# A change to a kernel

A Trainium2 kernel in raw Bass. Each change is traced through the code before it is run; then its result is given, and at the end why.

## The inputs

From the reference program:

~~~python
D_MODEL = 1024
BATCH = 1
SEQ = 256
DEPTH = 1
CHUNK = 64
N_MOD = 6
EPS = 1e-6
M_HEADS = 4
M_QK_DIM = 128
M_V_DIM = 256
M_QK_WIDTH = M_HEADS * M_QK_DIM
M_V_WIDTH = M_HEADS * M_V_DIM
CONV_WIDTH = 4
A_HEADS = 8
Q_LORA = 384
KV_LORA = 256
QK_NOPE = 128
QK_ROPE = 64
V_HEAD = 128
A_V_WIDTH = A_HEADS * V_HEAD
ROPE_THETA = 10000.0
Q_BLOCK = 128
N_BRANCHES = 2
IN_SIZES = (M_QK_WIDTH, M_QK_WIDTH, M_V_WIDTH, M_V_WIDTH, M_HEADS, M_HEADS,
            Q_LORA, KV_LORA, QK_ROPE, N_BRANCHES * D_MODEL)
D_IN = sum(IN_SIZES)
IN_SPLIT_POINTS = tuple(sum(IN_SIZES[:i + 1]) for i in range(len(IN_SIZES) - 1))
N_GROUPS = 4
EXPERTS_PER_GROUP = 8
N_EXPERTS = N_GROUPS * EXPERTS_PER_GROUP
TOP_K = 2
D_EXPERT = 256
MOE_BLOCK = 128
HEAD_DIM = 64
BLOCK_Q = 128
RMS_EPS = 1e-6
NEG_INF = -1e30
TINY = 1e-30
FOX_HEADS = 4
FORGET_BIAS_INIT = 3.0
DIL_WINDOWS = (128, 512, 2048)
DIL_RATES = (1, 4, 16)
DIL_HEADS_PER_GROUP = 2
NSA_HEADS = 6
NSA_KV_GROUPS = 2
NSA_SEL_TOPK = 8
def setup_inputs(seed=0):
    out = dict(first_inputs(seed))
    for name, value in second_inputs(seed + 1).items():
        if name != "x":
            out[name + "_2"] = value
    return out
def setup_inputs(seed=0):
    import zlib
    import numpy as np
    out = dict(_drawn_inputs(seed))
    spreads = {}
    factors = {'mod_b': 3.111,
     'norm1_g': 8.0,
     'conv_b': 8.0,
     'igate_b': 8.0,
     'fgate_b': 6.259,
     'q_norm_g': 8.0,
     'kv_norm_g': 8.0,
     'norm2_g': 5.02,
     'b_group': 8.0,
     'b_router': 8.0,
     'norm1_g_2': 6.038,
     'cmp_pe_2': 8.0,
     'norm2_g_2': 3.609,
     'conv_b_2': 5.184,
     'final_g_2': 2.786}
    for name, (base, spread) in spreads.items():
        noise = np.random.default_rng([zlib.crc32(name.encode()), seed]).standard_normal(out[name].shape)
        drawn = base * np.exp(spread * noise) if base else spread * noise
        out[name] = __import__('jax').numpy.asarray(drawn.astype(out[name].dtype))
    for name, factor in factors.items():
        out[name] = (out[name] * factor).astype(out[name].dtype)
    return out
~~~

## The kernel

This version passes the check below. Parts that the changes do not touch are left out, as marked.

~~~python
from contextlib import ExitStack
import numpy as np
import concourse.bass as bass
from concourse import mybir
F32 = mybir.dt.float32
F32R = mybir.dt.float32r
BF16 = mybir.dt.bfloat16
ALU = mybir.AluOpType
ACT = mybir.ActivationFunctionType
AX = mybir.AxisListType
GELU = 0.7978845608028654
P = 128
RAW = 648
T, D = 256, 1024
NT, KD = T // P, D // P
EPS = 1e-6
NEG = -1e30
TINY = 1e-30
MH, MQK, MV = 4, 128, 256
AH, QL, KVL, NOPE, ROPE, VH = 8, 384, 256, 128, 64, 128
CONV = 4
NG, EG, NE, DE = 4, 8, 32, 256
HD = 64
FOXH, DILH, NSAH, KVG = 4, 6, 6, 2
DILW, DILR = (128, 512, 2048), (1, 4, 16)
CB, CS, CH = 32, 16, 256
NC = (T - CB) // CS + 1
DFF, FB = 2816, 2816 // 128
FP = FB // 2
SPAN = P + T
# ... lines 31 to 51 left out
    at, out = 0, {}
# ... lines 53 to 56 left out
CONST, NCONST = columns([
# ... lines 58 to 63 left out
VEC, NVEC = columns([
# ... lines 65 to 67 left out
ROW, NROW = columns([("gate1", D), ("gate2", D), ("final1", D), ("final2", D), ("brouter", NG + NE),
# ... lines 69 to 83 left out
class Chain:
    def __init__(self, eng, sem):
        self.eng, self.sem, self.n, self.loop = eng, sem, 0, None
    def __call__(self, ins):
        self.n += 1
        ins.then_inc(self.sem, 1)
        self.eng.wait_ge(self.sem, self.n if self.loop is None else self.loop + self.n)
    def later(self, ins):
        self.n += 1
        ins.then_inc(self.sem, 1)
    def start(self, i, per):
        self.loop, self.per = i * per, per
    def end(self, trips):
# ... lines 97 to 109 stand in the diff
    with ExitStack() as ctx:
        def sb(name, *shape, dt=F32):
            return ctx.enter_context(nc.sbuf_tensor(name, [P, *shape], dt))
        def here():
            return -(-nc.sbuf_base // 32) * 32
# ... lines 115 to 135 left out
        small = sb("small", 512)
        att_at = here()
        att = sb("att", 2, 3, SPAN)
        pT_at = here()
        pT = sb("pT", 3, SPAN)
# ... lines 141 to 143 left out
        def const(name, a=0, b=None):
            lo, hi = CONST[name]
            return cst[:, lo + a:(hi if b is None else lo + b)]
        def v(name, a=0, b=None):
            lo, hi = VEC[name]
            return vec[:, lo + a:(hi if b is None else lo + b)]
        def row(name, a=0, b=None):
            lo, hi = ROW[name]
            return rows[0:1, lo + a:(hi if b is None else lo + b)].partition_broadcast(P)
        ident = const("ident")
# ... lines 154 to 187 left out
        raw = dflat[:, 0:NT * RAW].rearrange("p (t n) -> p t n", t=NT)
# ... lines 189 to 248 left out
        fmT = part("fmT", 0, 17, T)
        kvflat = part("kvc", after("fmT"), CB * KVG * NC + 2)
        kvc = kvflat[:, 0:CB * KVG * NC].rearrange("p (i j n) -> p i j n", i=2, j=CB // 2)
        tv = part("tv", after("kvc"), NT, 512)
        tvb = part("tvb", after("tv"), NT, 384)
        gc = part("gc", after("tvb"), NT, 3 * NSAH)
# ... lines 255 to 257 left out
        vc = part("vc", after("kcT"), KVG, HD)
        pcm = part("pcm", after("vc"), NT * NSAH, NC)
        fox = part("fox", after("pcm"), 4, T)
        gel = part("gel", after("fox"), 4, 2, 2 * KVG * NC)
        bias2 = part("bias2", after("gel"), NROW - ROW["b2v"][0])
        yT2 = hflat.rearrange("p (c n) -> p c n", c=8)
        pcT = part("pcT", after("bias2"), NSAH, T)
# ... lines 265 to 300 left out
        sel = at("sel", att_at + 4 * 1024, 2, NT, 2 * P, dt=F32R)
# ... lines 302 to 316 left out
        ps = ctx.enter_context(nc.psum_tensor("ps", [P, 8, 512], F32))
        s_vec, s_const, s_table, s_x, s_brow, s_final, s_bias2, s_out = (
            sem(n) for n in ("s_vec", "s_const", "s_table", "s_x", "s_brow", "s_final", "s_bias2", "s_out"))
        s_ring = [sem("s_ring0"), sem("s_ring1")]
# ... lines 321 to 330 left out
        s_grp, s_gv, s_ga = sem("s_grp"), sem("s_gv"), sem("s_ga")
# ... lines 332 to 336 left out
        s_sc, s_sfree, s_nm, s_exp, s_p, s_pt, s_pTc, s_pv, s_y = (
            sem(n) for n in ("s_sc", "s_sfree", "s_nm", "s_exp", "s_p", "s_pt", "s_pTc", "s_pv", "s_y"))
# ... lines 339 to 352 left out
        s_qh, s_ql, s_qu = sem("s_qh"), sem("s_ql"), sem("s_qu")
# ... lines 354 to 363 left out
        ALL = LOADS + LOADS2
        NL = {name: n for n, (name, _, _) in enumerate(ALL)}
# ... lines 366 to 378 left out
        GROUPS = [("misc0", "a"), ("misc1", "a"), ("ckv", "a"), ("kr", "v"), ("qk0", "v"), ("qk1", "v"), ("qk2", "v"),
# ... lines 380 to 388 left out
        GI = {name: n for n, (name, _) in enumerate(GROUPS)}
        SPLIT = [("cq", ("misc0", "misc1")), ("ckr", ("ckv", "kr")), ("qk0", ("qk0", "qk1")), ("qk1", ("qk2", "qk3"))]
# ... lines 391 to 398 left out
        LI = {name: n for n, (name, _) in enumerate(SPLIT)}
        LG, LH = LI["g0"], LI["h0"]
        def quarter(name, q, kind):
            _, c, n = ALL[NL[name]]
            if kind == "high":
                return (wh1 if LI[name] < L2 else wh2)[:, q, 0:2 * n]
            return (wl if kind == "low" else ring)[:, NL[name] % 2, 1024 * q:1024 * q + 2 * n]
# ... lines 406 to 415 left out
        HM = 4
# ... lines 417 to 422 left out
        def emptied(eng, n):
            who = GROUPS[n][1]
            count = sum(1 for g in GROUPS[:n + 1] if g[1] == who)
            eng.wait_ge(s_ga if who == "a" else s_gv, count)
# ... lines 427 to 581 left out
        def _(pe):
# ... lines 583 to 668 left out
            def split_quarter(n, q):
                load, groups = SPLIT[n]
                pe.wait_ge(s_ql, 4 * n + q + 1)
                if n == 0:
                    pe.wait_ge(s_hTv, max(q + 1, 2))
                if n == L2:
                    pe.wait_ge(s_hTv, 8 + 2 * (q + 1))
                if load in ("out0", "wo0"):
                    pe.wait_ge(s_ml, (4 if load == "out0" else 8) + q + 1)
                for name in groups:
                    if q == 0 and name in GI:
                        group_start(name)
                    for p, (out, operands) in enumerate(outputs_of(name)):
                        for c in (2 * q, 2 * q + 1):
                            for k, (i, j) in enumerate(((0, 0), (0, 1), (1, 0))):
                                x, y = operands(c)
                                mm = pe.matmul(out, x[i], y[j], start=(p, c, k) == (0, 0, 0),
                                               stop=(c, k) == (KD - 1, 2), skip_group_check=True)
                    if q == 3:
                        mm.then_inc(USED[load][0], 1)
                if q < 3:
                    mm.then_inc(s_qu, 1)
# ... lines 691 to 802 left out
            def attention(todo, set0, unit0, out0, scores, value, outputs, finished, fill):
# ... lines 804 to 809 left out
                for u in range(len(todo) + 1):
                    if u < len(todo):
                        kind, heads = todo[u]
                        for g, h in enumerate(heads):
                            s = at[u] + g
                            if s - set0 >= 2:
                                pe.wait_ge(s_sfree, s - 1)
                            scores(ps[:, s % 2, 0:SPAN], kind, h).then_inc(s_sc, 1)
                    if u < 1:
                        fill(u)
                    if u >= 1:
                        kind, heads = todo[u - 1]
                        pe.wait_ge(s_p, unit0 + u)
                        for g, h in enumerate(heads):
                            s = at[u - 1] + g
                            if s - set0 >= 2:
                                pe.wait_ge(s_pTc, s - 1)
                            src = att[:, (unit0 + u - 1) % 2, g, :]
                            b = ps[:, 3 + s % 2, :]
                            pe.transpose(b[:, 0:P], src[:, 0:P], ident)
                            pe.transpose(b[:, P:T], src[:, P:T], ident)
                            pe.transpose(b[:, T:SPAN], src[:, T:SPAN], ident).then_inc(s_pt, 1)
                        if u < len(todo):
                            fill(u)
                        for g, h in enumerate(heads):
                            s = at[u - 1] + g
                            pe.wait_ge(s_pTc, s + 1)
                            lo, hi = outputs(kind, h)
                            first, last = finished(kind)
# ... lines 839 to 849 stand in the diff
                            if last:
                                o += 1
            def scores1(b, kind, h):
                r = (h % 2) * ROPE
                for lo, q0, n in ((0, 0, P), (P, P, T)):
                    pe.matmul(b[:, lo:lo + n], qnT[:, h, q0:q0 + P], knT[:, h, 0:n], start=True, stop=False)
                    mm = pe.matmul(b[:, lo:lo + n], qrT[r:r + ROPE, h // 2, q0:q0 + P], krT[r:r + ROPE, 0:n],
# ... lines 857 to 860 left out
            emptied(pe, GI["g1"])
            attention(UNITS1, 0, 0, 0, scores1,
# ... lines 863 to 866 left out
            pe.wait_ge(s_sfree, AH)
            pe.wait_ge(s_pTc, AH)
# ... lines 869 to 875 left out
            pe.wait_ge(s_y, AH)
            pe.wait_ge(s_ya, AH)
# ... lines 878 to 921 left out
            for t in range(NT):
                pe.wait_ge(s_hnh, t + 1)
                for n in range(2):
                    pe.matmul(ps[:, 2 * t + n, :], ident, hn[:, t, n * 512:(n + 1) * 512], start=True, stop=False,
                              skip_group_check=True)
            for t in range(NT):
                pe.wait_ge(s_hnh, NT + t + 1)
                for n in range(2):
                    pe.matmul(ps[:, 2 * t + n, :], minus, hnh[:, t, n * 512:(n + 1) * 512], start=False, stop=True,
                              skip_group_check=True).then_inc(s_diff, 1)
            def prod(out, w, x, start, stop, skip=False):
                for n, (a, b) in enumerate(((0, 0), (0, 1), (1, 0))):
                    mm = pe.matmul(out, w[a], x[b], start=start and n == 0, stop=stop and n == 2,
                                   skip_group_check=skip)
# ... lines 936 to 1206 left out
            for t in range(NT):
                for h in range(NSAH):
                    g, r = h // 3, h % 3
                    q = fmT[g * HD:(g + 1) * HD, 10 + r, t * P:(t + 1) * P]
                    at = (3 * t + r) * NC
                    mm = pe.matmul(ps[:, 3 + g, at:at + NC], q, kcT[g * HD:(g + 1) * HD, 0:NC], start=True, stop=True)
            mm.then_inc(s_cs, 1)
            split_quarter(LH + 1, 2)
            split_quarter(LH + 1, 3)
            pe.wait_ge(s_cp, 1)
            for h in range(NSAH):
                for t in range(NT):
                    at = (h % 2) * T + t * P
                    mm = pe.transpose(ps[0:NC, 5 + h // 2, at:at + P], pcm[:, t * NSAH + h, :], ident)
            mm.then_inc(s_cpt, 1)
# ... lines 1222 to 1256 stand in the diff
                    w = wtile(f"{br}{half}")
                    for t in range(NT):
                        if i == 2:
                            pe.wait_ge(s_gv, VGROUPS + 2 * half + t + 1)
                        mm = token(ps[:, 4 * (i % 2) + 2 * half + t, :], t, w, 0, 512, yT2[:, c0:c0 + nk, :], nk
                                   ).then_inc(s_br, 1)
            turn_merged(1)
            split_load("wo0")
            split_load("wo1")
            open_sums()
# ... lines 1267 to 1271 left out
        def _(act):
# ... lines 1273 to 1275 left out
            def row_squares():
                for t in range(NT):
                    link(nc.scalar.activation(hn[:, t, :], xs[:, t, :], ACT.Square,
                                              accum_out=small[:, 16 + t:17 + t]))
# ... lines 1280 to 1283 left out
            def first_columns(half):
                act.wait_ge(s_mev, half + 1)
                for c in range(4 * half, 4 * half + 4):
                    if c % 2 == 0:
                        act.wait_ge(s_tr, c // 2 + 1)
                    ins = nc.scalar.activation(hTh1[:, c, :], ps[:, c // 2, (c % 2) * T:(c % 2 + 1) * T], ACT.Identity,
                                               scale=modT[:, 32 + c:33 + c], bias=modT[:, c:c + 1])
                    if c % 2:
                        ins.then_inc(s_hTa, 1)
# ... lines 1293 to 1298 left out
            def weights_high(n, quarters=(0, 1, 2, 3)):
                name = SPLIT[n][0]
                for q in quarters:
                    quarter_landed(act, name, q)
                    if n:
                        quarter_used(act, n - 1, q)
                    nc.scalar.activation(quarter(name, q, "high"), quarter(name, q, "raw"), ACT.Copy).then_inc(s_qh, 1)
# ... lines 1306 to 1313 left out
            for t in range(NT):
                grouped(act, f"misc{t}")
                nc.scalar.copy(raw[:, t, 0:392], bank(f"misc{t}")[:, 0:392]).then_inc(s_ga, 1)
# ... lines 1317 to 1319 left out
            for t in range(NT):
                ins = nc.scalar.copy(raw[:, t, 392:RAW], bank("ckv")[:, t * KVL:(t + 1) * KVL])
            ins.then_inc(s_ga, 1)
            weights_high(LI["qk0"], (3,))
            act.wait_ge(s_ga, 3)
            for t in range(NT):
                link(nc.scalar.activation(att[:, 0, 0, :], raw[:, t, 0:QL], ACT.Square,
                                          accum_out=small[:, 20 + t:21 + t]))
                link(nc.scalar.activation(att[:, 0, 0, 0:KVL], raw[:, t, 392:RAW], ACT.Square,
                                          accum_out=small[:, 22 + t:23 + t]))
# ... lines 1330 to 1337 left out
            def values_out(i):
                grouped(act, f"v{i}")
                src = bank(f"v{i}").rearrange("p (h d) -> p h d", h=2)
                nc.scalar.copy(vaug[:, i % 2, 2 * (i // 2):2 * (i // 2) + 2, 0:MV], src).then_inc(s_ga, 1)
# ... lines 1342 to 1412 left out
            def attention(todo, set0, unit0, out0, scale, dest, last_of, fill):
                def columns(u, at):
                    for g, h in enumerate(todo[u][1]):
                        s = at[u] + g
                        act.wait_ge(s_pt, s + 1)
                        if s >= 3:
                            act.wait_ge(s_pv, s - 2)
                        nc.scalar.copy(pT[:, s % 3, :], ps[:, 3 + s % 2, 0:SPAN]).then_inc(s_pTc, 1)
                n, at = set0, []
                for _, heads in todo:
                    at.append(n)
                    n += len(heads)
                o = out0
                for u in range(len(todo) + 1):
                    wide = max(len(heads) for _, heads in todo[max(u - 1, 0):u + 1]) == 3
                    if wide and u >= 1:
                        columns(u - 1, at)
                    if u < len(todo):
                        kind, heads = todo[u]
                        ui = unit0 + u
                        g = len(heads)
                        act.wait_ge(s_nm, ui + 1)
                        a = att[:, ui % 2, 0:g, :]
                        sm = small[:, 32 + 8 * (ui % 2):40 + 8 * (ui % 2)]
                        nc.scalar.activation(a[:, :, 0:P], a[:, :, 0:P], ACT.Exp, scale=scale, bias=sm[:, 0:1],
                                             accum_out=sm[:, 2:3])
                        nc.scalar.activation(a[:, :, P:SPAN], a[:, :, P:SPAN], ACT.Exp, scale=scale, bias=sm[:, 1:2],
                                             accum_out=sm[:, 3:4]).then_inc(s_exp, 1)
                    if u >= 1:
                        kind, heads = todo[u - 1]
                        if not wide:
                            columns(u - 1, at)
                        if u == len(todo):
                            fill(u)
                        if last_of(kind):
                            for g, h in enumerate(heads):
                                act.wait_ge(s_pv, at[u - 1] + g + 1)
                                d, lo, hi = dest(kind, h)
                                nc.scalar.copy(d, ps[lo:hi, 6 + o % 2, 0:T]).then_inc(s_y, 1)
                                o += 1
                    if u < len(todo):
                        fill(u)
# ... lines 1455 to 1513 left out
            def selected(g, b):
                act.wait_ge(s_stw, g + 1)
                nc.scalar.copy(selT[:, (g // 2) % 2, g % 2, :], ps[:, b, 0:T]).then_inc(s_stc, 1)
# ... lines 1517 to 1528 left out
            for o, g in enumerate(ORDER):
# ... lines 1530 to 1548 left out
                nc.scalar.copy(aT[:, :, :], ps[:, b, 0:T].rearrange("p (f n) -> p f n", f=2)).then_inc(s_atc, 1)
# ... lines 1550 to 1571 left out
            def sums_square(t, scale=1.0):
                nc.scalar.activation(xs[:, t, :].rearrange("p (a n) -> p a n", a=2), ps[:, 2 * t:2 * t + 2, :],
                                     ACT.Square, scale=scale, accum_out=small[:, 16 + t:17 + t]).then_inc(s_ss, 1)
# ... lines 1575 to 1586 left out
            def keys_out(name, c0, n):
                grouped(act, name)
                for j in range(n):
                    ins = nc.scalar.activation(fmT[:, c0 + j, :], bank(name)[:, j * T:(j + 1) * T], ACT.Identity,
                                               bias=v("b2f", c0 + j, c0 + j + 1))
                ins.then_inc(s_ga, 1)
            for n in range(L2, LH):
# ... lines 1594 to 1598 left out
                if SPLIT[n][0] == "kk":
                    act.wait_ge(s_lf, 2)
                    link(nc.scalar.activation(fox[0:FOXH, 1, :], fox[0:FOXH, 1, :], ACT.Exp, scale=-1.0))
                    nc.scalar.activation(fox[0:FOXH, 2, :], fox[0:FOXH, 1, :], ACT.Ln, bias=1.0).then_inc(s_le, 1)
            nc.scalar.activation(gc, gc, ACT.Tanh, scale=0.5).then_inc(s_gct, 1)
            for i in range(2):
                act.wait_ge(s_hid, i + 1)
                nc.scalar.copy(hidp[:, i, :], ps[:, 4 + i, 0:CH]).then_inc(s_hth, 1)
            act.wait_ge(s_hu, 1)
            nc.scalar.activation(gel[:, 3], gel[:, 2], ACT.Tanh, scale=GELU).then_inc(s_hth, 1)
            def gate_tanh2(i):
                act.wait_ge(s_gv, VGROUPS - 12 + i + 1)
                sl = g2[:, i % 2, 512 * (i // 2):512 * (i // 2 + 1)]
                nc.scalar.activation(sl, sl, ACT.Tanh, scale=0.5).then_inc(s_ggu, 1)
            weights_high(LH + 1)
            gate_tanh2(0)
            gate_tanh2(1)
            weights_high(LH + 2, (0, 1))
            act.wait_ge(s_ce, 1)
            nc.scalar.activation(pcm, pcm, ACT.Exp).then_inc(s_cx, 1)
            weights_high(LH + 2, (2, 3))
            act.wait_ge(s_cpt, 1)
            for i in range(3):
                nc.scalar.copy(pcT[0:NC, 2 * i:2 * i + 2, :], ps[0:NC, 5 + i, :].rearrange("p (a b) -> p a b", a=2)
# ... lines 1623 to 1644 stand in the diff
            high(0, 0, 0, 0, n1, 0)
            part_squares(0, 4)
            part_squares(1, 4)
            columns_high(3, 4, v("g4"), hTs[:, 0])
            high(1, 0, 0, 0, n1, 0)
# ... lines 1650 to 1660 left out
        def _(pool):
            link = Chain(pool, c_pool)
            pool.wait_ge(s_zero, 1)
            def power(dst, src, n, ready, count, done):
                pool.wait_ge(ready, count)
                nc.gpsimd.tensor_tensor(dst, src, small[:, 496:496 + n], ALU.pow).then_inc(done, 1)
            power(small[:, 18:20], small[:, 18:20], 2, s_ms, 1, s_rstd)
            def weights_low(first, last):
                for n in range(first, last):
                    name = SPLIT[n][0]
                    for q in range(4):
                        pool.wait_ge(s_qh, 4 * n + q + 1)
                        nc.gpsimd.tensor_tensor(quarter(name, q, "low"), quarter(name, q, "raw"),
                                                quarter(name, q, "high"), ALU.subtract).then_inc(s_ql, 1)
# ... lines 1675 to 1677 left out
            def output_parts(h):
                pool.wait_ge(s_y, h + 1)
                link(nc.gpsimd.tensor_copy(yah[:, h, :], ya[:, h, :]))
                nc.gpsimd.tensor_tensor(yal[:, h, :], ya[:, h, :], yah[:, h, :], ALU.subtract).then_inc(s_ya, 1)
# ... lines 1682 to 1685 left out
            pool.wait_ge(s_ql, 4 * LI["ba1"])
# ... lines 1687 to 1689 left out
            def select_pair(q):
                if q >= 1:
                    pool.wait_ge(s_stw, 2 * q)
                for k in range(2):
                    for t in range(NT):
                        for h in range(2):
                            g = ORDER[2 * q + h]
                            ins = nc.gpsimd.tensor_scalar(sel12[:, k, t, h * P:(h + 1) * P], const("iota"),
# ... lines 1698 to 1737 left out
            pool.wait_ge(s_ql, 4 * (LH + 6))
# ... lines 1739 to 1743 left out
        def _(dve):
# ... lines 1745 to 1947 left out
            def attention(todo, set0, unit0, scale, bias, fill=None):
                n, at = set0, []
                for _, heads in todo:
                    at.append(n)
                    n += len(heads)
                for u in range(len(todo) + 1):
                    if u >= 1:
                        kind, heads = todo[u - 1]
                        ui = unit0 + u - 1
                        a = att[:, ui % 2, 0:len(heads), :]
                        sm = small[:, 32 + 8 * (ui % 2):40 + 8 * (ui % 2)]
                        dve.wait_ge(s_exp, ui + 1)
                        link(V.tensor_scalar(sm[:, 4:6], sm[:, 2:4], TINY, None, ALU.max))
                        link(V.reciprocal(sm[:, 4:6], sm[:, 4:6]))
                        if kind in ("sel", "win"):
                            j = 3 * heads[0] + (1 if kind == "sel" else 2)
                            link(V.tensor_tensor(sm[:, 4:6], sm[:, 4:6], gc[:, :, j:j + 1].rearrange("p t o -> p (t o)"),
                                                 ALU.mult))
                        V.tensor_scalar(a[:, :, 0:P], a[:, :, 0:P], sm[:, 4:5], None, ALU.mult)
                        V.tensor_scalar(a[:, :, P:SPAN], a[:, :, P:SPAN], sm[:, 5:6], None, ALU.mult).then_inc(s_p, 1)
                    if u < len(todo):
                        kind, heads = todo[u]
                        ui = unit0 + u
                        a = att[:, ui % 2, 0:len(heads), :]
                        sm = small[:, 32 + 8 * (ui % 2):40 + 8 * (ui % 2)]
                        if u >= 2:
                            dve.wait_ge(s_pt, at[u - 1])
                        for g, h in enumerate(heads):
                            s = at[u] + g
                            dve.wait_ge(s_sc, s + 1)
                            tile, slope = bias(kind, g, h)
                            V.scalar_tensor_tensor(a[:, g, :], tile, slope, ps[:, s % 2, 0:SPAN], ALU.mult, ALU.add
                                                   ).then_inc(s_sfree, 1)
                        dve.wait_ge(s_sfree, at[u] + len(heads))
                        V.tensor_reduce(sm[:, 0:1], a[:, :, 0:P], AX.XY, ALU.max, negate=True).then_inc(c_dve, 1)
                        link.n += 1
                        if scale is None:
                            V.tensor_reduce(sm[:, 1:2], a[:, :, P:SPAN], AX.XY, ALU.max, negate=True
                                            ).then_inc(s_nm, 1)
                        else:
                            link(V.tensor_reduce(sm[:, 1:2], a[:, :, P:SPAN], AX.XY, ALU.max, negate=True))
                            V.tensor_scalar(sm[:, 0:2], sm[:, 0:2], scale, None, ALU.mult).then_inc(s_nm, 1)
                    if fill:
                        fill(u)
# ... lines 1992 to 2119 left out
            link(V.tensor_tensor(spot, spot, wide(const("first")), ALU.add))
# ... lines 2121 to 2210 left out
            def split_act(src, b):
                flat = [aTs[:, b, s].rearrange("p f n -> p (f n)") for s in range(2)]
                link(V.tensor_copy(flat[0], src))
                V.tensor_tensor(flat[1], src, flat[0], ALU.subtract).then_inc(s_aT, 1)
            def low(m, i, b, k, slot0, last=False):
                par, dst = (b + k) % 2, 0 if last else m
                dve.wait_ge(s_hi[m], 2 * i + b + k + 1)
                src = dring[:, par, :] if m == 2 else ring[:, (slot0 + par) % 2, m * W3:(m + 1) * W3]
                V.tensor_tensor(wsp[:, dst, 1, :], src, wsp[:, dst, 0, :], ALU.subtract).then_inc(s_lo[m], 1)
# ... lines 2220 to 2247 left out
            def columns_out(name, c0, n, scale):
                grouped(dve, name)
                for j in range(n):
                    src = bank(name)[:, j * T:(j + 1) * T]
                    if scale:
                        ins = V.tensor_scalar(fmT[:, c0 + j, :], src, v("b2f", c0 + j, c0 + j + 1), 0.125, ALU.add,
                                              ALU.mult)
                    else:
                        ins = V.tensor_scalar(fmT[:, c0 + j, :], src, v("b2f", c0 + j, c0 + j + 1), None, ALU.add)
                ins.then_inc(s_gv, 1)
# ... lines 2258 to 2280 left out
            f = fox[0:FOXH]
            for t in range(NT):
                V.tensor_tensor(gc[:, t, :], bank("gf")[:, t * 3 * NSAH:(t + 1) * 3 * NSAH], bias2[:, 896:914], ALU.add)
            V.tensor_scalar(f[:, 0, :], bank("gf")[0:FOXH, T:2 * T], v("fab")[0:FOXH, :], None, ALU.add).then_inc(s_gv, 1)
            emptied(dve, GI["gf"])
            V.scalar_tensor_tensor(f[:, 1, :], f[:, 0, :], -1.0, f[:, 0, :], ALU.mult, ALU.max).then_inc(s_lf, 1)
            for t in range(NT):
                grouped(dve, f"vv{t}")
                V.tensor_tensor(tv[:, t, :], bank(f"vv{t}"), bias2[:, 0:512], ALU.add).then_inc(s_gv, 1)
            for t in range(NT):
                grouped(dve, f"vb{t}")
                V.tensor_tensor(tvb[:, t, :], bank(f"vb{t}")[:, 0:384], bias2[:, 512:896], ALU.add).then_inc(s_gv, 1)
            dve.wait_ge(s_le, 2)
# ... lines 2294 to 2299 stand in the diff
            link(V.tensor_copy(hu, ps[:, 4:6, CH:CH + 60]))
            link(V.tensor_tensor(hw, hu, hu, ALU.mult))
            link(V.tensor_scalar(hw, hw, 0.044715, 1.0, ALU.mult, ALU.add))
            V.tensor_tensor(hz, hw, hu, ALU.mult).then_inc(s_hu, 1)
            dve.wait_ge(s_hth, 3)
            link(V.scalar_tensor_tensor(hw, ht, 1.0, hu, ALU.add, ALU.mult))
            V.tensor_scalar(hidT.rearrange("p a b c -> p a (b c)"), hw, 0.5, None, ALU.mult).then_inc(s_hg, 1)
            def gate_bias(i):
                grouped(dve, f"h{i}")
                V.tensor_tensor(g2[:, i % 2, 512 * (i // 2):512 * (i // 2 + 1)], bank(f"h{i}"),
                                bias2[:, 914 + 512 * (i // 2):914 + 512 * (i // 2 + 1)], ALU.add).then_inc(s_gv, 1)
            gate_bias(0)
            gate_bias(1)
            dve.wait_ge(s_kc, 1)
            link(V.tensor_copy(kcT[:, 0:NC], ps[:, 6, 0:NC]))
            V.tensor_copy(vc[0:NC], ps[0:NC, 7, 0:2 * HD].rearrange("p (g d) -> p g d", g=KVG)).then_inc(s_kce, 1)
# ... lines 2316 to 2321 left out
            for g in range(KVG):
                link(V.tensor_tensor(pf.rearrange("p (t g n) -> p t g n", t=NT, g=KVG)[:, :, g, :],
                                     ps[:, 3 + g, 0:NT * 3 * NC].rearrange("p (t n) -> p t n", t=NT),
                                     const("cbias").rearrange("p (t g n) -> p t g n", t=NT, g=KVG)[:, :, g, :], ALU.add))
            cm, cl = small[:, 420:432], small[:, 432:444]
            m3 = cm.rearrange("p (a o) -> p a o", o=1)
            link(V.tensor_reduce(m3, pcm, AX.X, ALU.max))
            V.tensor_tensor(pcm, pcm, m3.to_broadcast([P, NT * NSAH, NC]), ALU.subtract).then_inc(s_ce, 1)
            dve.wait_ge(s_cx, 1)
            link(V.tensor_tensor(pf, pf, const("cmask"), ALU.mult))
            link(V.tensor_reduce(cl.rearrange("p (a o) -> p a o", o=1), pcm, AX.X, ALU.add))
            link(V.tensor_scalar(cl, cl, TINY, None, ALU.max))
            link(V.reciprocal(cl, cl))
            link(V.tensor_tensor(cl.rearrange("p (t h) -> p t h", t=NT), cl.rearrange("p (t h) -> p t h", t=NT),
                                 gc[:, :, 0:3 * NSAH:3], ALU.mult))
            V.tensor_tensor(pcm, pcm, cl.rearrange("p (a o) -> p a o", o=1).to_broadcast([P, NT * NSAH, NC]), ALU.mult
# ... lines 2338 to 2361 stand in the diff
                        dve.wait_ge(s_br, 8 + 4 * i + 2 * half + t + 1)
                        if i == 0:
                            dve.wait_ge(s_ggu, 12)
                        cs = slice(512 * half, 512 * (half + 1))
                        gsl = g2[:, t, i * D + 512 * half:i * D + 512 * (half + 1)]
                        p = ps[:, 4 * (i % 2) + 2 * half + t, :]
# ... lines 2368 to 2370 left out
                        else:
                            link(V.scalar_tensor_tensor(gsl, gsl, 1.0, p, ALU.add, ALU.mult))
                            ins = V.tensor_tensor(merged2[:, t, cs], merged2[:, t, cs], gsl, ALU.add)
                            if i == 1:
                                link(ins)
                            else:
                                ins.then_inc(s_mrg, 1)
            pairs_low(2, hTh2, hTl)
            V.tensor_scalar(two, ident, 2.0, None, ALU.mult).then_inc(s_zero, 1)
# ... lines 2380 to 2393 left out
            def feed(i, b, slot0, last=False):
                dve.wait_ge(s_gate, 2 * i + b + 1)
                acc, z, th = ft[:, b, :], ft[:, 3, :], tmp[:, 0, :]
                for k in range(3):
                    for f in range(2):
# ... lines 2399 to 2401 left out
                        if k == 0:
                            ins = V.tensor_scalar(d, src, par[:, 2:3], par[:, 3:4], ALU.mult, ALU.add)
                        else:
                            ins = V.scalar_tensor_tensor(d[:, k:T], src[:, 0:T - k], par[:, 2 - k:3 - k], d[:, k:T],
# ... lines 2406 to 2410 left out
                ins.then_inc(s_fsq, 1)
# ... lines 2412 to 2438 left out
def constants():
    c = np.zeros((P, NCONST), np.float32)
    def put(name, value):
        lo, hi = CONST[name]
# ... lines 2443 to 2462 left out
    slope = np.float32(NSA_SLOPE)[None, None, :, None]
# ... lines 2464 to 2506 left out
    tiles.update({"fox": np.concatenate([c2["qa"], c2["ka"]], 1), "dilq": c2["qb"], "dilk": c2["kb"],
                  "nsaq": pairs(c2["qc"]), "kcvw": np.concatenate([c2["kc"], c2["vc"]], 1),
                  "kk": np.concatenate([c2["ksl"], c2["kwn"], c2["gc"], c2["fa"]], 1),
                  "vv": np.concatenate([c2["va"], c2["vsl"], c2["vwn"]], 1), "vb": c2["vb"],
                  "ck": a["cmp_k_w1_2"][0], "cv": a["cmp_v_w1_2"][0]})
# ... lines 2512 to 2531 left out
        lo, hi = VEC[name]
# ... lines 2533 to 2564 left out
~~~

## The check

Each version is built for the chip and then run in the instruction-level simulator with its race detector on. The run must end, and the outputs must be finite and agree with the reference within bounds. A version can fail by a data race, a semaphore race, a deadlock, NaN or inf, wrong values, a read of memory that it has not written, or a refusal by the build. The simulator fills memory that was never written with NaN and refuses most reads of bytes that still belong to an earlier tile.

## Change 1, to the kernel above

~~~diff
--- before.py
+++ after.py
@@ -97,13 +97,16 @@
         self.n += self.per * (trips - 1)
         self.loop = None
 def units():
-    out = [("fox", (h,)) for h in range(FOXH)]
+    out = [("fox", (h, h + 1)) for h in range(0, FOXH, 2)]
     out += [("dil", tuple(2 * g + p for g in range(3))) for p in range(2)]
-    for h in range(NSAH):
-        out += [("sel", (h,)), ("win", (h,))]
+    for h in range(NSAH // KVG):
+        out += [("sel", (h, h + 3)), ("win", (h, h + 3))]
     return out
 UNITS1 = [("mla", (h,)) for h in range(AH)]
 UNITS2 = units()
+AT2 = [AH + sum(len(heads) for _, heads in UNITS2[:u]) for u in range(len(UNITS2))]
+FILL2 = [(0, 1), (2, 3), (4, 5), (6, 7), (8,), (9, 10), (11,), (12,), (13,), (14,), (15,)]
+HALVES = ((0, 0, P), (P, P, T))
 DIL_SLOPE = [2.0 ** (-8.0 * (2 * h + 1) / 12) for h in range(DILH)]
 NSA_SLOPE = [2.0 ** (-8.0 * (2 * h + 2) / 12) for h in range(NSAH)]
 def build(nc, x, consts, vecs, rows, mod, wa, experts, wb, ffn, out):
@@ -839,11 +842,8 @@
                             if first and o - out0 >= 2:
                                 pe.wait_ge(s_y, o - 1)
                             dst = ps[lo:hi, 6 + o % 2, :]
-                            if first and kind == "sel":
-                                pe.matmul(dst[:, 0:T], vc[0:NC, h // 3, :], pcT[0:NC, h, :], start=True, stop=False,
-                                          skip_group_check=True)
                             v0, v1 = value(kind, h)
-                            pe.matmul(dst[:, 0:T], v0, pT[:, s % 3, 0:T], start=first and kind != "sel", stop=False,
+                            pe.matmul(dst[:, 0:T], v0, pT[:, s % 3, 0:T], start=first, stop=False,
                                       skip_group_check=True)
                             pe.matmul(dst[:, P:T], v1, pT[:, s % 3, T:SPAN], start=False, stop=last,
                                       skip_group_check=True).then_inc(s_pv, 1)
@@ -1222,35 +1222,100 @@
             pe.wait_ge(s_cpc, 3)
             pe.wait_ge(s_fsc, 1)
             emptied(pe, GI["h3"])
-            def scores2(b, kind, h):
+            def scores_one(s, h):
+                if s - AH >= 2:
+                    pe.wait_ge(s_sfree, s - 1)
+                r = (h % 2) * HD
+                for lo, q0, n in HALVES:
+                    mm = pe.matmul(ps[:, s % 2, lo:lo + n], fmT[r:r + HD, 4 + h // 2, q0:q0 + P],
+                                   fmT[r:r + HD, 7 + h // 2, 0:n], start=True, stop=True)
+                mm.then_inc(s_sc, 1)
+            def scores_two(s0, kind, h):
+                if s0 > AH:
+                    pe.wait_ge(s_sfree, s0)
+                q, k = (h // 2, 2 + h // 2) if kind == "fox" else (10 + h, 15 if kind == "sel" else 16)
+                for lo, q0, n in HALVES:
+                    for r in range(2):
+                        half = slice(r * HD, (r + 1) * HD)
+                        mm = pe.matmul(ps[:, (s0 + r) % 2, lo:lo + n], fmT[half, q, q0:q0 + P], fmT[half, k, 0:n],
+                                       start=(lo == 0 or kind != "fox"), stop=kind != "fox", skip_group_check=True)
+                        if kind != "fox" and lo:
+                            mm.then_inc(s_sc, 1)
                 if kind == "fox":
-                    r, q, k = h % 2, fmT[:, h // 2, :], fmT[:, 2 + h // 2, :]
-                elif kind == "dil":
-                    r, q, k = h % 2, fmT[:, 4 + h // 2, :], fmT[:, 7 + h // 2, :]
-                else:
-                    r, q, k = h // 3, fmT[:, 10 + h % 3, :], fmT[:, 15 if kind == "sel" else 16, :]
-                r = r * HD
-                for lo, q0, n in ((0, 0, P), (P, P, T)):
-                    mm = pe.matmul(b[:, lo:lo + n], q[r:r + HD, q0:q0 + P], k[r:r + HD, 0:n], start=True,
-                                   stop=kind != "fox")
-                    if kind == "fox":
-                        mm = pe.matmul(b[:, lo:lo + n], ident[0:FOXH, h:h + 1].to_broadcast([FOXH, P]),
-                                       fox[0:FOXH, 3, 0:n], start=False, stop=True)
-                return mm
-            def value2(kind, h):
-                if kind == "fox":
-                    return tv[:, 0, h * HD:(h + 1) * HD], tv[:, 1, h * HD:(h + 1) * HD]
-                if kind == "dil":
-                    return tvb[:, 0, h * HD:(h + 1) * HD], tvb[:, 1, h * HD:(h + 1) * HD]
-                at = (256 if kind == "sel" else 384) + (h // 3) * HD
-                return tv[:, 0, at:at + HD], tv[:, 1, at:at + HD]
-            def outputs2(kind, h):
-                r = h // 3 if kind in ("sel", "win") else h % 2
-                return r * HD, (r + 1) * HD
-            attention(UNITS2, AH, AH, AH, scores2, value2, outputs2,
-                      lambda kind: (kind != "win", kind != "sel"),
-                      lambda u: split_quarter(LH + 2 + u // 4, u % 4) if u < 16 else None)
-            pe.wait_ge(s_y, AH + FOXH + DILH + NSAH)
+                    for lo, q0, n in HALVES:
+                        for r in range(2):
+                            heads = slice(r * HD, r * HD + FOXH)
+                            one = ident[heads, r * HD + h + r:r * HD + h + r + 1]
+                            mm = pe.matmul(ps[:, (s0 + r) % 2, lo:lo + n], one.to_broadcast([FOXH, P]),
+                                           fox[heads, 3, 0:n], start=False, stop=True, skip_group_check=True)
+                            if lo:
+                                mm.then_inc(s_sc, 1)
+            def turn_shares(u):
+                pe.wait_ge(s_p, AH + u + 1)
+                for g in range(len(UNITS2[u][1])):
+                    s = AT2[u] + g
+                    if s - AH >= 2:
+                        pe.wait_ge(s_pTc, s - 1)
+                    for lo in (0, P, T):
+                        mm = pe.transpose(ps[:, 3 + s % 2, lo:lo + P], att[:, (AH + u) % 2, g, lo:lo + P], ident)
+                    mm.then_inc(s_pt, 1)
+            def values_one(s, h, o):
+                pe.wait_ge(s_pTc, s + 1)
+                if o - AH >= 2:
+                    pe.wait_ge(s_y, o - 1)
+                r = (h % 2) * HD
+                dst = ps[r:r + HD, 6 + o % 2, :]
+                pe.matmul(dst[:, 0:T], tvb[:, 0, h * HD:(h + 1) * HD], pT[:, s % 3, 0:T], start=True, stop=False,
+                          skip_group_check=True)
+                pe.matmul(dst[:, P:T], tvb[:, 1, h * HD:(h + 1) * HD], pT[:, s % 3, T:SPAN], start=False, stop=True,
+                          skip_group_check=True).then_inc(s_pv, 1)
+            def values_two(s0, kind, h, o):
+                pe.wait_ge(s_pTc, s0 + 2)
+                if kind != "win" and o - AH >= 2:
+                    pe.wait_ge(s_y, o - 1)
+                if kind == "sel":
+                    for r in range(2):
+                        pe.matmul(ps[r * HD:(r + 1) * HD, 6 + o % 2, 0:T], vc[0:NC, r, :], pcT[0:NC, h + 3 * r, :],
+                                  start=True, stop=False, skip_group_check=True)
+                v0 = {"fox": h * HD, "sel": 256, "win": 384}[kind]
+                for r in range(2):
+                    pe.matmul(ps[r * HD:(r + 1) * HD, 6 + o % 2, 0:T], tv[:, 0, v0 + r * HD:v0 + (r + 1) * HD],
+                              pT[:, (s0 + r) % 3, 0:T], start=kind == "fox", stop=False, skip_group_check=True)
+                for r in range(2):
+                    pe.matmul(ps[r * HD:(r + 1) * HD, 6 + o % 2, P:T], tv[:, 1, v0 + r * HD:v0 + (r + 1) * HD],
+                              pT[:, (s0 + r) % 3, T:SPAN], start=False, stop=kind != "sel", skip_group_check=True
+                              ).then_inc(s_pv, 1)
+            def gate_product(n):
+                split_quarter(LH + 2 + n // 4, n % 4)
+            o = AH
+            for u in range(len(UNITS2) + 1):
+                todo = list(FILL2[u])
+                if u < len(UNITS2):
+                    kind, heads = UNITS2[u]
+                    if kind == "dil":
+                        scores_one(AT2[u], heads[0])
+                        scores_one(AT2[u] + 1, heads[1])
+                        gate_product(todo.pop(0))
+                        scores_one(AT2[u] + 2, heads[2])
+                    else:
+                        scores_two(AT2[u], kind, heads[0])
+                if len(todo) == 2 or u in (0, len(UNITS2)):
+                    gate_product(todo.pop(0))
+                if u >= 1:
+                    turn_shares(u - 1)
+                for n in todo:
+                    gate_product(n)
+                if u >= 1:
+                    kind, heads = UNITS2[u - 1]
+                    if kind == "dil":
+                        for g, h in enumerate(heads):
+                            values_one(AT2[u - 1] + g, h, o)
+                            o += 1
+                    else:
+                        values_two(AT2[u - 1], kind, heads[0], o)
+                        if kind != "sel":
+                            o += 1
+            pe.wait_ge(s_y, o)
             for i, (br, c0, nk) in enumerate((("pa", 0, 2), ("pb", 2, 3), ("pc", 5, 3))):
                 for half in range(2):
                     landed(pe, f"{br}{half}")
@@ -1623,22 +1688,59 @@
                                ).then_inc(s_cpc, 1)
             gate_tanh2(2)
             gate_tanh2(3)
-            def gates_between(u):
-                if u < 12:
-                    weights_high(LH + 3 + u // 4, (u % 4,))
-                if u in (4, 8, 12, 16):
-                    gate_tanh2(HM + (u - 4) // 2)
-                    gate_tanh2(HM + (u - 4) // 2 + 1)
-            def dest2(kind, h):
-                if kind == "fox":
-                    c, r = h // 2, h % 2
-                elif kind == "dil":
-                    c, r = 2 + h // 2, h % 2
-                else:
-                    c, r = 5 + h % 3, h // 3
-                return yT2[r * HD:(r + 1) * HD, c, :], r * HD, (r + 1) * HD
-            attention(UNITS2, AH, AH, AH, 1.0, dest2, lambda kind: kind != "sel",
-                      gates_between)
+            def shares_out(u):
+                for g in range(len(UNITS2[u][1])):
+                    s = AT2[u] + g
+                    act.wait_ge(s_pt, s + 1)
+                    if s >= 3:
+                        act.wait_ge(s_pv, s - 2)
+                    nc.scalar.copy(pT[:, s % 3, :], ps[:, 3 + s % 2, 0:SPAN]).then_inc(s_pTc, 1)
+            def exponentials(u):
+                kind, heads = UNITS2[u]
+                sm = small[:, 96 + 16 * (u % 2):112 + 16 * (u % 2)]
+                for t, (lo, hi) in enumerate(((0, P), (P, SPAN))):
+                    act.wait_ge(s_nm, AH + 2 * u + t + 1)
+                    if kind == "dil":
+                        a = att[:, (AH + u) % 2, :, lo:hi]
+                        ins = nc.scalar.activation(a, a, ACT.Exp, bias=sm[:, t:t + 1], accum_out=sm[:, 4 + t:5 + t])
+                    else:
+                        for g in range(2):
+                            a, n = att[:, (AH + u) % 2, g, lo:hi], 2 * t + g
+                            ins = nc.scalar.activation(a, a, ACT.Exp, bias=sm[:, n:n + 1],
+                                                       accum_out=sm[:, 4 + n:5 + n])
+                ins.then_inc(s_exp, 1)
+            o = AH
+            for u in range(len(UNITS2) + 1):
+                late = u >= 1 and u < len(UNITS2) and UNITS2[u][0] != "dil" and len(FILL2[u]) == 2
+                if u >= 1 and not late:
+                    shares_out(u - 1)
+                if u < len(UNITS2):
+                    exponentials(u)
+                if late:
+                    shares_out(u - 1)
+                if u >= 1:
+                    kind, heads = UNITS2[u - 1]
+                    h = heads[0]
+                    if kind == "dil":
+                        for g, h in enumerate(heads):
+                            act.wait_ge(s_pv, AT2[u - 1] + g + 1)
+                            r = (h % 2) * HD
+                            nc.scalar.copy(yT2[r:r + HD, 2 + h // 2, :], ps[r:r + HD, 6 + o % 2, 0:T]).then_inc(s_y, 1)
+                            o += 1
+                    elif kind != "sel":
+                        act.wait_ge(s_pv, AT2[u - 1] + 2)
+                        nc.scalar.copy(yT2[:, h // 2 if kind == "fox" else 5 + h, :], ps[:, 6 + o % 2, 0:T]
+                                       ).then_inc(s_y, 1)
+                        o += 1
+                for n in FILL2[u]:
+                    if n < 12:
+                        weights_high(LH + 3 + n // 4, (n % 4,))
+                for n in FILL2[u - 1] if u >= 1 else ():
+                    if n % 4 == 3:
+                        gate_tanh2(HM + n // 2 - 1)
+                        gate_tanh2(HM + n // 2)
+            gate_tanh2(10)
+            gate_tanh2(11)
             weights_high(LI["wo0"])
             merged_high(1, hTh2)
             weights_high(LI["wo1"])
@@ -2294,6 +2396,7 @@
             link(V.scalar_tensor_tensor(f[:, 0, :], f[:, 0, :], 0.0, f[:, 2, :], ALU.min, ALU.subtract))
             link(V.tensor_tensor_scan(f[:, 3, :], const("ones")[0:MH, 0:1].to_broadcast([MH, T]), f[:, 0, :], 0.0,
                                       ALU.mult, ALU.add))
+            link.later(V.tensor_scalar(fox[HD:HD + FOXH, 3, :], f[:, 3, :], -1.0, None, ALU.mult))
             V.tensor_scalar(f[:, 3, :], f[:, 3, :], -1.0, None, ALU.mult).then_inc(s_fsc, 1)
             dve.wait_ge(s_hid, 3)
             hu, hw, hz, ht = (gel[:, k] for k in range(4))
@@ -2338,24 +2441,68 @@
                             ).then_inc(s_cp, 1)
             gate_bias(2)
             gate_bias(3)
-            def bias2_tile(kind, g, h):
-                if kind == "fox":
-                    return const("causal"), 1.0
-                if kind == "dil":
-                    return const("dil", g * SPAN, (g + 1) * SPAN), DIL_SLOPE[h]
-                return const("dist"), NSA_SLOPE[h]
-            def beside(u):
-                if 1 <= u < 13:
-                    n = 4 * (LH + 3) + u - 1
-                    name, q = SPLIT[n // 4][0], n % 4
-                    dve.wait_ge(s_qh, n + 1)
-                    dve.wait_ge(s_ql, n)
-                    V.tensor_tensor(quarter(name, q, "low"), quarter(name, q, "raw"), quarter(name, q, "high"),
-                                    ALU.subtract).then_inc(s_ql, 1)
-                if u % 4 == 3 and u < 16:
-                    for k in range(2):
-                        gate_bias(HM + u // 2 - 1 + k)
-            attention(UNITS2, AH, AH, None, bias2_tile, beside)
+            def gate_low(n):
+                name, q = SPLIT[LH + 3 + n // 4][0], n % 4
+                dve.wait_ge(s_qh, 4 * (LH + 3) + n + 1)
+                dve.wait_ge(s_ql, 4 * (LH + 3) + n)
+                V.tensor_tensor(quarter(name, q, "low"), quarter(name, q, "raw"), quarter(name, q, "high"),
+                                ALU.subtract).then_inc(s_ql, 1)
+            def shares(u):
+                kind, heads = UNITS2[u]
+                sm = small[:, 96 + 16 * (u % 2):112 + 16 * (u % 2)]
+                a = att[:, (AH + u) % 2, 0:len(heads), :]
+                dve.wait_ge(s_exp, AH + u + 1)
+                n = 2 if kind == "dil" else 4
+                r = sm[:, 8:8 + n]
+                link(V.tensor_scalar(r, sm[:, 4:4 + n], TINY, None, ALU.max))
+                link(V.reciprocal(r, r))
+                if kind in ("sel", "win"):
+                    j = 3 * heads[0] + (1 if kind == "sel" else 2)
+                    r4 = r.rearrange("p (t g) -> p t g", t=NT)
+                    link(V.tensor_tensor(r4, r4, gc[:, :, j:j + 10:9], ALU.mult))
+                for t, (lo, hi) in enumerate(((0, P), (P, SPAN))):
+                    if kind == "dil":
+                        ins = V.tensor_scalar(a[:, :, lo:hi], a[:, :, lo:hi], r[:, t:t + 1], None, ALU.mult)
+                    else:
+                        each = r[:, 2 * t:2 * t + 2].rearrange("p (g o) -> p g o", o=1)
+                        ins = V.tensor_tensor(a[:, :, lo:hi], a[:, :, lo:hi], each.to_broadcast([P, 2, hi - lo]),
+                                              ALU.mult)
+                ins.then_inc(s_p, 1)
+            def maxima(u):
+                kind, heads = UNITS2[u]
+                sm = small[:, 96 + 16 * (u % 2):112 + 16 * (u % 2)]
+                a = att[:, (AH + u) % 2, 0:len(heads), :]
+                if u >= 2:
+                    dve.wait_ge(s_pt, AT2[u - 1])
+                for g, h in enumerate(heads):
+                    s = AT2[u] + g
+                    dve.wait_ge(s_sc, s + 1)
+                    tile, slope = {"fox": (const("causal"), 1.0), "dil": (const("dil", g * SPAN, (g + 1) * SPAN),
+                                                                         DIL_SLOPE[h % DILH])
+                                   }.get(kind, (const("dist"), NSA_SLOPE[h]))
+                    V.scalar_tensor_tensor(a[:, g, :], tile, slope, ps[:, s % 2, 0:SPAN], ALU.mult, ALU.add
+                                           ).then_inc(s_sfree, 1)
+                dve.wait_ge(s_sfree, AT2[u] + len(heads))
+                for t, (lo, hi) in enumerate(((0, P), (P, SPAN))):
+                    if kind == "dil":
+                        V.tensor_reduce(sm[:, t:t + 1], a[:, :, lo:hi], AX.XY, ALU.max, negate=True).then_inc(s_nm, 1)
+                    else:
+                        V.tensor_reduce(sm[:, 2 * t:2 * t + 2], a[:, :, lo:hi], AX.X, ALU.max, negate=True
+                                        ).then_inc(s_nm, 1)
+            for u in range(len(UNITS2) + 1):
+                if u >= 1:
+                    shares(u - 1)
+                    for n in FILL2[u - 1]:
+                        if n % 4 == 3:
+                            gate_bias(HM + n // 2 - 1)
+                            gate_bias(HM + n // 2)
+                if u < len(UNITS2):
+                    maxima(u)
+                for n in FILL2[u - 1] if u >= 1 else ():
+                    if n < 12:
+                        gate_low(n)
+            gate_bias(10)
+            gate_bias(11)
             for i in range(3):
                 for half in range(2):
                     for t in range(NT):
~~~

### Trace

1. Hunks in order.
- `units()` pairs fox heads and sel/win heads, giving 10 units. `AT2`, `FILL2` and `HALVES` are new.
- The shared PE `attention` loses its sel branch.
- The PE second attention is written out: score banks 0/1, transpose banks 3/4, output banks 6/7, and semaphores `s_sc`, `s_sfree`, `s_p`, `s_pt`, `s_pTc`, `s_pv`, `s_y`.
- ACT gets its own loop, with statistics in `small[:, 96:128]` and two `s_nm` waits per unit.
- DVE copies the fox row to `fox[64:68,3]`.
- The DVE loop becomes `shares`, `maxima`, `gate_low`, with `gate_bias(10)` and `gate_bias(11)` after the loop.

2. Slots. AH = 8, fox units hold 2+2, dil 3+3, and six sel/win units hold 2 each. `AT2` = 8, 10, 12, 15, 18, 20, 22, 24, 26, 28, ending at slot 29. `FILL2` has 11 entries covering 0..15 once. Outputs: 2 fox + 6 dil + 3 win = 11, so `o` ends at 19. ACT increments `s_y` 11 times from 8, so `pe.wait_ge(s_y, o)` is met exactly.

3. Does the shared PE `attention` still serve the first half? `UNITS1` contains only "mla", so `start=first` equals the old value there.

4. Fox bias operand. `ident[heads, r*HD+h+r]` for r=1, h=2 is partitions 64..67, column 67, which selects fox row 67, head 3. Those rows are written by `link.later(V.tensor_scalar(fox[HD:HD+FOXH, 3, :], ...))` before the op that raises `s_fsc`, on the same FIFO engine, and PE has `pe.wait_ge(s_fsc, 1)`. The source row is overwritten only by the following instruction. Its output quadrant differs from the previous output's (0 against 2), so by the Trainium skill's VectorE page it is held until the earlier one finishes.

5. Do the fox start flags lose a sum? The `lo == 0` matmul in each bank starts and clears the bank's bits. Columns 128..383 then find clear bits and overwrite. The K=4 matmuls add. The PSUM page's zero-region rule supports this. The two row halves r=0 and r=1 write different banks, so row tiles do not meet in one bank.

6. Score reuse. At `s0`=10, `pe.wait_ge(s_sfree, 10)` means slots 8 and 9 have been read. At 18 the count 18 covers 16 and 17. Dil slot 14 waits for 13, so slot 12 has been read. Both increments in `scores_two` come in slot order, so `s_sc` s+1 names the right bank.

7. Transposes and copies. Slot 10 waits for `s_pTc` 9, and slot 14 for 13, supplied by `shares_out(2)`. ACT at u=3 is not `late`, so it copies before `exponentials(3)`. `late` holds only for u=1 and u=5, where unit u-1 has two heads and needs no copy from its own unit. Slot 12 needs `s_pv` 10, raised by `values_two` at PE u=1.

8. Values. Sel starts with `vc` on both partition halves of one bank; `tv` and then win accumulate without start. The bank stays `6 + o % 2` because sel does not raise `o`. Slot 29's win uses o=18, bank 6, whose wait of `s_y` 17 was made in the preceding sel.

9. Statistics. `s_nm` goes to 8+2u+t+1, and ACT waits for the same number. ACT's exponentials on columns 0:128 overlap only DVE's reduction of 128:384, which is disjoint. `r4` indexes 2t+g. `gc[:, :, j:j+10:9]` with largest j=8 reads 8 and 17 of 18. Who else uses `small[:, 96:128]` is in omitted lines.

10. Can the gate work deadlock? Product n+4 needs `gate_low(n)`, which needs ACT's high part n, which needs product n. Product 4 (PE u=2) needs low 0, issued at DVE u=1 after `maxima(1)`, from a high part at ACT u=0. Product 12 (u=7) needs low 8, DVE u=5. Product 15 (u=10) needs low 11, DVE u=7. If h6 must wait for h4/h5 to be emptied, DVE does that at u=2 after `shares(1)`, which needs nothing on PE later than `scores(1)`. No cycle appears.

11. The removed DVE block also carried an order. Before, `beside(15)` ran `gate_bias(10)` and `gate_bias(11)` ahead of the iteration that scaled unit 15 and raised its `s_p`. PE could not transpose unit 15, nor reach the branch matmuls, until those two readers had finished. After the change, DVE at u=10 runs `shares(9)`, raises `s_p`, and only then reaches `gate_bias(10)` and `gate_bias(11)`.

12. Which PSUM do those read? `gate_bias` reads `bank(f"h{i}")`. The bank table is omitted, but while products 12..15 accumulate h10/h11, the attention holds banks 0/1, 3/4 and 6/7. Banks 2 and 5 are left for these two full 512-column groups.

13. What does PE do next? At u=10 it runs product 15, `turn_shares(9)`, `values_two`, then `pe.wait_ge(s_y, o)`. That comes from ACT copies made before `gate_tanh2(10)`, so it says nothing of DVE's later reads. The branch loop then writes `ps[:, 4 * (i % 2) + 2 * half + t, :]`: i=0, half=1, t=0 is bank 2; i=1, half=0, t=1 is bank 5.

14. Does any wait close this? `landed(pe, ...)` concerns weight arrival; its body is omitted. The printed wait `pe.wait_ge(s_gv, VGROUPS + ...)` applies only when `i == 2`. `emptied(pe, GI["h3"])` covers an earlier group. DVE's `s_br` wait orders DVE after PE, not the reverse. ACT's `gate_tanh2(10)` waits for `s_gv`, yet its signal reaches DVE through `s_ggu`, not PE at i=0. The DVE read and the PE write of bank 2 therefore have no printed order. The Trainium skill's PSUM page says engines on the same bank and quadrant must be guarded by semaphore.

15. Weighing. Indexing, accumulation and slot cycles hold. The fault is the lost evacuation order for h10/h11: DVE usually gets there first, but nothing printed makes PE wait. An unordered PE write against a DVE read of banks 2 and 5 is expected to be reported as a data race; the residual doubt is an unseen wait in `landed`.

Verdict before the run: it fails with a data race (chance of passing: 30 in 100).

### Result

The version failed with a data race.

~~~text
PsumBankConflict: PSUM bank conflict (core 0): PE WRITE(ps) and the earlier DVE READ(ps) both use PSUM bank 2, partitions 0-31, and nothing orders them: the earlier instruction is DVE instruction #646 and engine PE is only synchronized with DVE instructions through #644.
Prior Instruction I-8317 : DVE TensorTensor wait:S[s_grp]>=65 out=[dt.float32@big_set+12774:[[21512, 128], [1, 512]]] in=[dt.float32@ps_set+1024:[[4096, 128], [1, 512]], dt.float32@big_set+18722:[[21512, 128], [1, 512]]] op=AluOpType.add  update:S[s_gv]++1
Current Instruction I-4778 :  PE Matmult wait:S[s_ring0]>=48 out=[dt.float32@ps_set+1024:[[4096, 128], [1, 512]]] in=[dt.float32@ring_set:[[8192, 128], [1, 512]], dt.float32@hn_set:[[2048, 128], [1, 128]]] start_tensor_calc=True stop_tensor_calc=False tile_size=(128, 128) tile_position=(0, 0) 
~~~

## Trying a fix

Steps 11 to 14 found it: DVE #646, updating `s_gv`, is a late `gate_bias` reading bank 2, and PE, synchronized through #644, starts a branch product there. PE has to wait for the `s_gv` counts of `h10` and `h11` before its first branch matmul, which covers bank 5 too.

~~~diff
--- before.py
+++ after.py
@@ -1317,4 +1317,5 @@
                             o += 1
             pe.wait_ge(s_y, o)
+            emptied(pe, GI["h11"])
             for i, (br, c0, nk) in enumerate((("pa", 0, 2), ("pb", 2, 3), ("pc", 5, 3))):
                 for half in range(2):
~~~

`emptied` makes PE wait until DVE has counted every group through `h11`, so both reads precede the branch writes. No cycle arises: DVE's last two `gate_bias` calls need product 15 and `shares(9)`, neither of which lies behind the new wait. Two risks remain: the group order rests on left-out lines, though the `gate_tanh2` counts suggest that h11 is last, and a fault may have been hidden, such as another user of `small[:, 96:128]`. The odds favour a pass. Chance of passing: 84 in 100.

The patched version passed the check.

The pass confirms that waiting for the last gate evacuations orders the branch writes; the patched version was not run on a chip. The patch cures the fault. It gives up overlap of the products in banks 0 and 1 with those reads; the wait could stand before half 1 of `pa`, so the forecast's "has to wait" before the first branch matmul asked for more than the two banks need. The forecast's "every group through `h11`" is false: `emptied` counts only groups whose `g[1] == who`. The order of `GROUPS` stands in left-out lines; that `h11` is last was inferred from the counts in `gate_tanh2`.

## Why change 1 failed

The deciding rule is in the Trainium skill's PSUM page: two engines on one bank and quadrant must be semaphore-guarded. Before the change, `s_p` of the last unit came after both gate reads, so PE's ordinary wait for the shares guarded these banks. If the accesses overlapped on a chip, `PSUM_COLLISION` and wrong reads could follow (not run).

The trace in hindsight. Steps 11 to 14 decided it and hold: the old order through `beside(15)`, the bank arithmetic, and the missing wait on PE. Recounted: slots 8 to 29, 11 outputs ending at `o` = 19, fill items 0 to 15, late units u = 1 and 5, and `gc` reads up to 17 all hold.

Step 12 inferred banks 2 and 5 without the bank table; the run confirmed bank 2. Step 14 left the body of `landed` open; the run showed that it gave PE no order after these reads. Bank 5 was not reported; the patched version's wait comes before that write too. The doubt in step 9 about other users of `small[:, 96:128]` was not settled by the failure, but the patched version passed with those columns in use.

To carry over. When a loop is re-paced so that PSUM evacuations move after the last semaphore the matmul engine consumes, check that the next matmul into each of those banks is still ordered after the evacuation, for example by a wait on its semaphore or on one raised by a later compute instruction of the same engine, as `s_p` was before the change.
